# A change to a kernel

A Trainium2 kernel in raw Bass. Each change is traced through the code before it is run; then its result is given, and at the end why.

## The inputs

From the reference program:

~~~python
D_MODEL = 1024
BATCH = 1
SEQ = 256
DEPTH = 1
CTX_LEN = 256
GRID_W = 64
D_CONV = 1024
CONV_W = 3
N_Q_HEADS = 8
N_KV_HEADS = 2
HEAD_DIM = 128
GROUP = N_Q_HEADS // N_KV_HEADS
ROPE_THETA = 10000.0
D_FF = 2816
Q_BLOCK = 128
EPS = 1e-6
N_MOD = 9
Q_W = N_Q_HEADS * HEAD_DIM
KV_W = N_KV_HEADS * HEAD_DIM
PIECE_WIDTHS = (D_CONV, D_CONV, D_CONV, Q_W, KV_W, KV_W, 2 * D_MODEL)
D_IN = int(sum(PIECE_WIDTHS))
SPLITS = tuple(int(s) for s in np.cumsum(PIECE_WIDTHS)[:-1])
N_HEADS = 8
HEAD_DIM_2 = 64
N_KV = 2
GROUP_2 = N_HEADS // N_KV
ROT_DIM = HEAD_DIM_2 // 4
ROPE_THETA_2 = 500000.0
CMP_BLOCK = 32
CMP_STRIDE = 16
CMP_HIDDEN = 4 * HEAD_DIM_2
SEL_BLOCK = 64
SEL_TOPK = 16
WINDOW = 512
N_NSA_BRANCHES = 3
ATTN_WIDTH = N_HEADS * HEAD_DIM_2
KV_WIDTH = N_KV * HEAD_DIM_2
POOL_WIDTH = 512
POOL_WINDOWS = (2, 4, 8, 16)
POOL_GROUP = POOL_WIDTH // len(POOL_WINDOWS)
D_FF_2 = 4 * D_MODEL
IN_WIDTH = sum(IN_SIZES)
NEG_INF = -1e30
FORCE_SCORE = 1e4
def setup_inputs(seed=0):
    out = dict(first_inputs(seed))
    for name, value in second_inputs(seed + 1).items():
        if name != "x":
            out[name + "_2"] = value
    return out
def setup_inputs(seed=0):
    import zlib
    import numpy as np
    out = dict(_drawn_inputs(seed))
    spreads = {}
    factors = {'ctx': 5.715,
     'norm1_g': 3.085,
     'norm3_g': 3.623,
     'q_norm_g': 8.0,
     'k_norm_g': 8.0,
     'cmp_pe_k_2': 64.0,
     'cmp_pe_v_2': 8.0}
    for name, (base, spread) in spreads.items():
        noise = np.random.default_rng([zlib.crc32(name.encode()), seed]).standard_normal(out[name].shape)
        drawn = base * np.exp(spread * noise) if base else spread * noise
        out[name] = __import__('jax').numpy.asarray(drawn.astype(out[name].dtype))
    for name, factor in factors.items():
        out[name] = (out[name] * factor).astype(out[name].dtype)
    return out
~~~

## The kernel

This version passes the check below. Parts that the changes do not touch are left out, as marked.

~~~python
import itertools
from contextlib import ExitStack
import concourse.bass as bass
from concourse import mybir
F32 = mybir.dt.float32
F32R = mybir.dt.float32r
ACT = mybir.ActivationFunctionType
ALU = mybir.AluOpType
AX_X = mybir.AxisListType.X
ds = bass.ds
P = 128
D = 1024
KD = D // P
S = 256
CTX = 256
NB = S + CTX
TT = S // P
# ... lines 18 to 20 left out
SLABS = (8, 8, 6)
# ... lines 22 to 25 left out
C_K = C_Q + HQ * HD
C_V = C_K + HKV * HD
C_GATE = C_V + HKV * HD
N_MOD = 9
MOD_TILES = N_MOD * KD
MOD_ORDER = (1, 0, 2, 3, 4, 5, 6, 7, 8)
# ... lines 32 to 39 stand in the diff
C2_KS = C2_KC + 2 * G2 * DH
C2_KW = C2_KS + 2 * G2 * DH
C2_GATE = C2_KC + 6 * G2 * DH
C2_POOL = C2_GATE + 3 * H2
C2_MERGE = C2_POOL + 512
CB, CS = 32, 16
# ... lines 46 to 58 left out
V_C, V_N1, V_N2, V_N3, V_F1, V_MIX, V_MLP, V_F2 = 0, *(KD * i for i in range(2, 9))
# ... lines 60 to 81 left out
LANDED = 16
def program(nc, a, out):
    with ExitStack() as ctx:
        def sb(name, shape, dt=F32):
            return ctx.enter_context(nc.sbuf_tensor(name, shape, dt))
        def sem(name):
            return ctx.enter_context(nc.semaphore(name))
# ... lines 89 to 95 left out
        h_hi = sb("h_hi", [P, KD, NB], F32R)
        h_lo = sb("h_lo", [P, KD, NB], F32R)
        sq = sb("sq", [P, KD, NB])
        s1 = sb("s1", [P, 2, NB])
        t1 = sb("t1", [P, 2, NB])
        scr = sb("scr", [P, 4 * D])
        cst = sb("cst", [P, K_END])
        ones = sb("ones", [P, P])
        vec = sb("vec", [P, V_END])
# ... lines 105 to 110 stand in the diff
        gate_half = sb("gate_half", [P, 2, KD, 2])
        var = sb("var", [P, 2 * TT])
        root = sb("root", [P, 32])
        rstd = sb("rstd", [P, 32])
        q_scale = sb("q_scale", [P, HQ * TT])
        q_cur = sb("q_cur", [P, 2, S])
# ... lines 117 to 135 left out
        ps_u = ctx.enter_context(nc.psum_tensor("ps_u", [P, 4, 512], F32))
        ps_a = ctx.enter_context(nc.psum_tensor("ps_a", [P, 4, 512], F32))
        sq_flat = sq[:].rearrange("p k n -> p (k n)")
        bm = vec[:, V_BM:V_BM + MOD_TILES]
        pec = vec[:, V_PE:V_END]
        wg = late_w[:, L_WG:L_POOL].rearrange("p (k m) -> p k m", k=KD)
# ... lines 142 to 147 stand in the diff
        q_rows = x[:, :, S:NB]
        k_all = sq[:, 0:2, :]
        v_feat = sq[:, 2:4, :]
        v_tok = sq_flat[:, 4 * NB:6 * NB].rearrange("p (k g d) -> p k g d", k=4, g=HKV)
        y_conv = scr[:, 4 * NB:8 * NB].rearrange("p (m n) -> p m n", m=KD)
        g_conv = wide_scr[:, 0, :].rearrange("p (m n) -> p m n", m=KD)
# ... lines 154 to 162 left out
        cmp_v = s1[:, 0, 0:CS * G2 * NC].rearrange("p (l g c) -> p l g c", l=CS, g=G2)
        cmp_in = (cmp_k, cmp_v)
        g_feat = s1[0:3 * H2, 1, 0:S]
        hid_rows = q_cur[0:G2 * NC, :, :]
        cmp_w = (wide_scr[:], sq[:].rearrange("p (c k) n -> p c (k n)", c=2))
        q2 = x[:, 0:4, S:NB]
        r_ff = q_cur[:, 0, :]
        gates2 = sq[:].rearrange("p m (a n) -> p m a n", a=2)
# ... lines 171 to 179 left out
        def segs(n):
            return [(0, slice(0, S))] if n == S else [(0, slice(0, S)), (1, slice(S, NB))]
# ... lines 182 to 185 left out
        late = sem("late_landed")
        raw_landed = [sem("raw_landed0"), sem("raw_landed1")]
        mod_landed = [sem(f"mod_landed{i}") for i in range(4)]
        cmp_landed = [sem("cmp_k_w_landed"), sem("cmp_v_w_landed")]
        h_ready = sem("w_hi_ready")
        l_ready = sem("w_lo_ready")
# ... lines 192 to 197 stand in the diff
        pad_ready = sem("silu_pad_ready")
        sq_ready = sem("squares_ready")
        sq_sums = sem("squares_summed")
        var_steps = sem("var_steps")
        stat_done = sem("stat_done")
        root_done = sem("root_done")
# ... lines 204 to 213 left out
        gate_ready = sem("gate_ready")
        silu_done = sem("silu_done")
        prod_done = sem("prod_done")
        hh_done = sem("h_hi_done")
# ... lines 218 to 295 left out
        def _(sp):
            def load(pr, k, kcs):
                sp.wait_ge(l_ready, 4 * pr + (2 * k + 2))
                cols = slice(0, kcs * 2 * P)
                sp.dma_start(raw[:, k % 2, cols], a["stream"][2 * pr + k, :, cols]).then_inc(raw_landed[k % 2], LANDED)
            def units(first, count, kcs=KD):
                with sp.Fori(0, count // 2) as p:
                    for j in range(2):
                        load(p, first + j, kcs)
                if count % 2:
                    load(0, first + count - 1, kcs)
            def run(first, end):
                units(first, end - first)
            def mod_load(u, slot):
                sp.dma_start(mod_slots[slot], a["mods"][u]).then_inc(mod_landed[slot], LANDED)
            for u in range(4):
                mod_load(u, u)
            load(0, 0, KD)
            for u in range(4, MOD_FRONT):
# ... lines 315 to 335 stand in the diff
                    ins = sp.dma_start(cmp_w[i][:, c, :], a["cmp_w"][2 * i + c])
                    ins.then_inc(cmp_landed[i], 16)
            run(FIRST["ffn2"], FIRST["ffn2"] + 4)
            sp.wait_ge(drained, FIRST["wout"] + 2)
            cmp_weights(0)
            run(FIRST["ffn2"] + 4, FIRST["kcvc"] - 4)
            units(FIRST["kcvc"] - 4, 4, SLABS[2])
            run(FIRST["kcvc"], FIRST["kcvc"] + 4)
            sp.wait_ge(xl_ready, 4 * KD)
            cmp_weights(1)
            run(FIRST["kcvc"] + 4, UNITS)
            for i in range(4):
                chunks = slice(2 * i, 2 * i + 2)
                sp.wait_ge(x_normed, 2 * i + 2)
                sp.dma_start(out[:, chunks, :], x[:, chunks, 0:S]).then_inc(stored, 16)
            sp.wait_ge(stored, 16 * 4)
        @block.gpsimd
        def _(pool):
            def sums(n, width):
                for kc in range(1, SUMMED):
# ... lines 356 to 358 left out
                    pool.tensor_tensor(sq[:, 0, 0:width], sq[:, 0, 0:width], sq[:, kc, 0:width], ALU.add).then_inc(sq_sums, 1)
            sums(0, NB)
            sums(1, NB)
            for g in range(HKV):
                with pool.Fori(0, 2) as p:
                    for j in range(2):
                        k = FIRST["conv"] + 4 * g + j
                        if j == 0:
                            pool.wait_ge(drained, FIRST["gates"] + 2 + GROUP * (g + 1))
# ... lines 368 to 371 left out
            def pool_group(i):
                w = POOLS[i]
                first = 7 * i
# ... lines 375 to 378 left out
                pool.wait_ge(pool_steps, first + 1)
                width, step = 1, 0
                bufs = (s1[:, 0, :], s1[:, 1, :])
                while width < w:
                    dst, lo = bufs[step % 2], 2 * width - 1
                    prev = p_pad if step == 0 else bufs[(step - 1) % 2]
                    ins = pool.tensor_tensor(dst[:, lo:PAD + S], prev[:, lo:PAD + S], prev[:, lo - width:PAD + S - width], ALU.add)
                    step += 1
                    ins.then_inc(pool_steps, 1)
                    pool.wait_ge(pool_steps, first + 1 + step)
# ... lines 389 to 391 left out
                pool.tensor_tensor(res[:, 0:PAD], sums_w[:, PAD:2 * PAD], cnt, ALU.mult)
                pool.tensor_scalar(res[:, PAD:S], sums_w[:, 2 * PAD:PAD + S], 1.0 / w, None, ALU.mult)\
                    .then_inc(pool_steps, 6 - step)
                pool.wait_ge(pool_steps, first + 7)
                pool.tensor_tensor(pooled[:, i, :], res[:, 0:S], pooled[:, i, :], ALU.subtract).then_inc(pooled_ready, 1)
# ... lines 397 to 408 left out
        def _(act):
# ... lines 410 to 413 left out
            def split(pr, k, half):
                if half == 0:
                    act.wait_ge(raw_landed[k % 2], LANDED * pr + LANDED * (k // 2 + 1))
                act.wait_ge(halves_done, 4 * pr + (2 * k + half + 1))
                cols = slice(half * HALF, (half + 1) * HALF)
                act.activation(w_hi[:, k % 2, cols], raw[:, k % 2, cols], ACT.Copy).then_inc(h_ready, 1)
# ... lines 420 to 424 left out
            def bank(k, t, n=S):
                return ps_u[:, 2 * (k % 2) + t, 0:n]
            act.wait_ge(vec_landed, 16)
            act.wait_ge(pad_ready, 1)
            for i in range(2):
                act.activation(sc_pad[:, :, i], vec[:, V_C + i * KD:V_C + (i + 1) * KD], ACT.Silu).then_inc(pad_ready, 1)
            def token_squares(half):
                for kc in range(4 * half, 4 * half + 4):
                    act.wait_ge(x_landed[half], 16)
                    act.activation(sq[:, kc, :], x[:, kc, :], ACT.Square).then_inc(sq_ready, 1)
# ... lines 435 to 452 left out
            def squares(pr, k, m, n, gain=None):
                act.wait_ge(drained, 2 * pr + (k + 3))
                for t in range(2):
                    if gain is not None:
                        act.activation(sq[:, m + t, S:NB], x[:, m + t, 0:S], ACT.Square, scale=vcol(gain, m + t))
                    act.activation(sq[:, m + t, 0:n], x[:, m + t, 0:n], ACT.Square).then_inc(sq_ready, 1)
            def out_step(pr, k0, i, n, gain=None, last=True, more=True):
                if last and i == 1:
                    prepare_root()
                if last and i in (1, 2):
                    squares(pr, k0 + i - 1, 2 * i - 2, n, gain)
                if last and i == 3:
                    squares(pr, k0 + 2, 4, n, gain)
                    squares(pr, k0 + 3, 6, n, gain)
                elif more:
                    splits(pr, k0 + i + 2)
# ... lines 469 to 477 left out
            act.dma_start(late_w[:], a["late"]).then_inc(late, 16)
            splits(0, 1)
            def swiglu(base, count, n, gain):
                def slab(pr, k, c, chunks, last):
                    with act.Fori(0, chunks // 2) as p:
                        for j in range(2):
                            split(pr + p, k + j + 2, 0)
                            done(pr + p, k + j)
                            act.activation(s1[:, j, 0:n], bank(k + j, 0, n), ACT.Silu).then_inc(silu_done, 1)
                            act.wait_ge(prod_done, c + 2 * p + (j + 1))
                            act.activation(h_hi[:, 2 * p + j, 0:n], t1[:, j, 0:n], ACT.Copy).then_inc(hh_done, 1)
# ... lines 489 to 496 left out
            act.wait_ge(late, 16)
# ... lines 498 to 503 left out
            for t in range(HKV):
                act.activation(s1[:, t, :], bank(k, t, NB), ACT.Square).then_inc(k_squared, 1)
# ... lines 506 to 509 left out
            with act.Fori(0, 2) as p:
                for j in range(2):
# ... lines 512 to 514 left out
                    for t in range(2):
                        act.activation(q_sq[:, 4 * p + (2 * j + t), :], bank(k, t), ACT.Square).then_inc(q_squared, 1)
                    split(p, k + 2, 1)
            def gates(p):
                for j in range(2):
# ... lines 520 to 523 left out
                    act.activation(g_attn[:, 2 * p + j, :], bank(k, 1), ACT.Sigmoid).then_inc(gates_done, 1)
# ... lines 525 to 534 left out
            def head1_hi(h):
                act.wait_ge(pv_done, h + 1)
                act.activation(h_hi[:, h, S:NB], ps_a[:, 2, 0:S], ACT.Copy).then_inc(oh_ready, 1)
            def head1(pr, i, first=False):
# ... lines 539 to 547 left out
                act.activation(s1[:, i % 2, 0:S], bank(k, 0), ACT.Copy).then_inc(cg_copied, 1)
# ... lines 549 to 558 left out
            with act.Fori(0, 2) as p:
                for j in range(2):
                    k = FIRST["bg"] + j
                    split(p, k + 2, 0)
                    for t in range(2):
                        act.wait_ge(y_done, 4 * p + (2 * j + t + 1))
                        act.activation(h_hi[:, 4 * p + (2 * j + t), 0:S], t1[:, t, 0:S], ACT.Copy).then_inc(yh_done, 1)
                    split(p, k + 2, 1)
            head1_hi(HQ - 1)
            with act.Fori(0, 4) as p:
                for j in range(2):
# ... lines 570 to 572 left out
                    act.activation(x_hi[:, 2 * p + j, 0:S], t1[:, j, 0:S], ACT.Copy).then_inc(zh_done, 1)
# ... lines 574 to 643 left out
            with act.Fori(0, 2) as p:
# ... lines 645 to 650 left out
            for i in range(4):
# ... lines 652 to 654 left out
                act.activation(h_hi[:, i, S:NB], mixed[:, i, :], ACT.Copy).then_inc(ph_done, 1)
# ... lines 656 to 659 left out
            for u in range(4):
# ... lines 661 to 666 left out
                act.activation(x_hi[:, 2 * u:2 * u + 2, 0:S], t1[:, 0, :].rearrange("p (m n) -> p m n", m=2), ACT.Copy)\
                   .then_inc(zh_done, 1)
            for i in range(4):
# ... lines 670 to 673 left out
                act.wait_ge(drained, k + 3)
# ... lines 675 to 677 left out
                for t in range(2):
                    act.activation(sq[:, m + t, 0:S], x[:, m + t, 0:S], ACT.Square).then_inc(sq_ready, 1)
            roots(4, 2)
            def relu2(pr, k, c, last):
                with act.Fori(0, 2) as p:
                    for j in range(2):
                        split(pr + p, k + j + 2, 0)
                        for t in range(2):
                            act.wait_ge(relu_done, c - 44 + 4 * p + (2 * j + t + 1))
                            act.activation(t1[:, t, 0:S], s1[:, t, 0:S], ACT.Square).then_inc(prod_done, 1)
                        for t in range(2):
                            act.wait_ge(prod_done, c + 4 * p + (2 * j + t + 1))
                            act.activation(h_hi[:, 4 * p + (2 * j + t), 0:S], t1[:, t, 0:S], ACT.Copy).then_inc(hh_done, 1)
                        split(pr + p, k + j + 2, 1)
                for i in range(4):
                    out_step(pr, k + 4, i, S, None, last, not (last and i >= 2))
            with act.Fori(0, SLABS2 - 1) as s:
                relu2(s * 4, FIRST["ff"], s * 8 + 44, False)
            relu2(0, FIRST["ff"] + 8 * (SLABS2 - 1), 44 + 8 * (SLABS2 - 1), True)
            roots(5, 2)
        @block.vector
        def _(dve):
            dve.memset(ones[:], 1.0).then_inc(ones_ready, 1)
# ... lines 701 to 710 stand in the diff
                cols = slice(half * HALF, (half + 1) * HALF)
                dve.wait_ge(h_ready, 4 * pr + (2 * k + half + 1))
                dve.tensor_tensor(w_lo[:, k % 2, cols], raw[:, k % 2, cols], w_hi[:, k % 2, cols].bitcast(F32),
                                  ALU.subtract).then_inc(l_ready, 1)
            def splits(pr, k):
                split(pr, k, 0)
                split(pr, k, 1)
            def done(pr, k):
                dve.wait_ge(halves_done, 4 * pr + (2 * k + 6))
            def bank(k, t, n=S):
                return ps_u[:, 2 * (k % 2) + t, 0:n]
# ... lines 722 to 729 stand in the diff
                dve.tensor_tensor(mods[:, cols, :], turned_cols, bm[:, cols].unsqueeze(2).broadcast_to([P, KD, 2]), ALU.add)\
                   .then_inc(mods_ready, 1)
                dve.wait_ge(mods_ready, c + 1)
            def scale_of(i, chunk, v):
                dve.scalar_tensor_tensor(am[:, i, :, :], mods[:, chunk * KD:(chunk + 1) * KD, :], 1.0,
                                         vec[:, v:v + KD].unsqueeze(2).broadcast_to([P, KD, 2]), ALU.add, ALU.mult)\
                   .then_inc(scale_ready, 1)
            def gates_of(i, chunk):
                dve.tensor_scalar(gate_half[:, i, :, :], mods[:, chunk * KD:(chunk + 1) * KD, :], 0.5, None, ALU.mult)\
                   .then_inc(gate_ready, 1)
            def spread(n, tiles):
# ... lines 741 to 743 left out
                for t in range(tiles):
                    ins = dve.tensor_scalar(t1[:, 0, t * P:(t + 1) * P], ident, rstd[:, t:t + 1], None, ALU.mult)
                ins.then_inc(diag_done, 1)
            def norm_lo(n, i, width, scale, shift, at=0, held=None, between=None):
                dve.wait_ge(rb_done, n + 1)
                def z(kc):
                    for s, cols in segs(width):
                        spread_cols = slice(at + cols.start, at + cols.stop)
                        ins = dve.scalar_tensor_tensor(sq[:, kc, cols], x[:, kc, cols], scale(kc, s), ps_a[:, 2, spread_cols],
                                                       ALU.mult, ALU.mult)
                    ins.then_inc(z_ready, 1)
                def lo(kc):
                    dve.wait_ge(xh_ready, 8 * i + kc + 1)
                    for s, cols in segs(width):
                        hi = x_hi[:, kc, cols].bitcast(F32)
                        if shift is None:
                            ins = dve.tensor_tensor(x_lo[:, kc, cols], sq[:, kc, cols], hi, ALU.subtract)
                        else:
                            ins = dve.scalar_tensor_tensor(x_lo[:, kc, cols], sq[:, kc, cols],
                                                           mods[:, shift * KD + kc, s:s + 1], hi, ALU.add, ALU.subtract)
# ... lines 764 to 781 left out
            def add_out(pr, k, m, n, gate, b=None):
                done(pr, k)
                b = k if b is None else b
                for t in range(2):
                    for s, cols in segs(n):
                        if gate is None:
                            ins = dve.tensor_tensor(x[:, m + t, cols], bank(b, t, n)[:, cols], x[:, m + t, cols], ALU.add)
                        else:
                            ins = dve.scalar_tensor_tensor(x[:, m + t, cols], bank(b, t, n)[:, cols], gate(m + t, s),
                                                           x[:, m + t, cols], ALU.mult, ALU.add)
                ins.then_inc(drained, 1)
            def out_step(pr, k0, i, n, gate, last=True, more=True):
                hurry = last and more and i >= 2
                if more and not (hurry and i == 3):
                    split(pr, k0 + i + 2, 0)
                add_out(pr, k0 + i, 2 * i, n, gate)
                if hurry and i == 3:
                    split(pr, k0 + i + 1, 1)
                if more and not hurry:
                    split(pr, k0 + i + 2, 1)
            dve.wait_ge(vec_ready, 1)
            spread(0, 4)
            modulation(0, 1, 0)
            scale_of(0, 1, V_N1)
            dve.wait_ge(scale_ready, 1)
            splits(0, 0)
            def after_scales():
                modulation(1, 0, 1)
            norm_lo(0, 0, NB, modulated(0, 1), 0, between=after_scales)
            splits(0, 1)
# ... lines 812 to 848 stand in the diff
                        outs(s * 6, base + 8, False)
                    pairs(0, base + 24, count + 16, SLABS[2])
                    outs(0, base + 24 + SLABS[2], True)
            swiglu(FIRST["ffn1"], 0, NB, 0)
            dve.wait_ge(wg_done, 1)
            dve.tensor_tensor(wg_lo[:], wg, wg_hi[:].bitcast(F32), ALU.subtract).then_inc(wg_ready, 1)
# ... lines 855 to 857 left out
            modulation(7, 7, 0)
            scale_of(2, 7, V_N3)
            modulation(8, 8, 1)
            gates_of(1, 8)
            dve.wait_ge(scale_ready, 3)
            dve.wait_ge(gate_ready, 2)
            k = FIRST["k"]
            split(0, k + 2, 0)
            for t in range(HKV):
                dve.wait_ge(k_squared, t + 1)
                ins = dve.tensor_scalar(k_all[:, t, :], bank(k, t, NB), vcol(V_KG, 0), None, ALU.mult)
                ins.then_inc(drained if t else k_gained, 1)
# ... lines 870 to 872 left out
            dve.tensor_copy(v_feat[:, 0, :], bank(k + 1, 0, NB))
            dve.tensor_copy(v_feat[:, 1, :], bank(k + 1, 1, NB)).then_inc(drained, 1)
# ... lines 875 to 878 left out
            for t in range(8):
                ins = dve.tensor_scalar(t1[:, t // 4, (t % 4) * P:(t % 4 + 1) * P], ident, rstd[:, t:t + 1], None, ALU.mult)
            ins.then_inc(kdiag_done, 1)
            def q_gain(i):
                kq = FIRST["q"] + i
                split(0, kq + 2, 0)
                for t in range(2):
                    dve.wait_ge(q_squared, 2 * i + t + 1)
                    ins = dve.tensor_scalar(q_rows[:, 2 * i + t, :], bank(kq, t), vcol(V_QG, 0), None, ALU.mult)
                ins.then_inc(drained, 1)
# ... lines 889 to 893 left out
            for t in range(HKV):
                dve.wait_ge(krb_done, t + 1)
                dve.tensor_tensor(k_all[:, t, :], k_all[:, t, :], ps_a[:, 2 + t, :], ALU.mult).then_inc(k_normed, 1)
            q_gain(2)
            dve.wait_ge(k_normed, 2)
            for t in range(HKV):
# ... lines 900 to 902 left out
                dve.tensor_tensor(t1[:, 0, 0:S], k_all[:, t, 0:S], cos1, ALU.mult)
                dve.tensor_tensor(t1[:, 1, 0:S], ps_a[:, 2 + t, 0:S], sin1, ALU.mult).then_inc(k_terms, 1)
                dve.wait_ge(k_terms, t + 1)
                dve.tensor_tensor(k_all[:, t, 0:S], t1[:, 0, 0:S], t1[:, 1, 0:S], ALU.add).then_inc(k_ready, 1)
# ... lines 907 to 909 left out
            dve.wait_ge(drained, FIRST["gates"] + 2)
            with dve.Fori(0, 4) as p:
                for j in range(2):
# ... lines 913 to 917 left out
                    dve.tensor_tensor(t1[:, j, S:NB], ps_a[:, 2 + j, 0:S], sin1, ALU.mult).then_inc(q_terms, 1)
                    dve.wait_ge(q_terms, h + 1)
                    dve.wait_ge(gates_done, h + 1)
                    dve.tensor_tensor(q_rows[:, h, :], t1[:, j, 0:S], t1[:, j, S:NB], ALU.add).then_inc(drained, 1)
# ... lines 922 to 925 left out
            dve.tensor_scalar(q_scale[:], rstd[:, 16:32], float(HD) ** -0.5, None, ALU.mult).then_inc(q_scaled, 1)
# ... lines 927 to 934 left out
            def head1(pr, i, first=False):
# ... lines 936 to 941 left out
                for qt in range(TT):
                    dve.tensor_scalar(neg_top[:, qt:qt + 1], top[:, qt:qt + 1], q_scale[:, ds(2 * h + qt, 1)], -1.0,
                                      ALU.mult, ALU.mult).then_inc(nb_ready, 1)
# ... lines 945 to 949 left out
                for qt in range(TT):
                    dve.tensor_scalar(probs[:, qt, :], probs[:, qt, :], inv[:, qt:qt + 1], None, ALU.mult).then_inc(p_ready, 1)
                split(pr, k + 2, 0)
                dve.wait_ge(cg_copied, h + 1)
                dve.tensor_tensor(u_pad[:, 1:S + 1], s1[:, i % 2, 0:S], bank(k, 1), ALU.mult).then_inc(u_ready, 1)
                dve.wait_ge(u_ready, h + 1)
                dve.tensor_scalar(t1[:, 0, 0:S], u_pad[:, 0:S], vcol(V_CONV, h), None, ALU.mult).then_inc(conv_terms, 1)
                dve.wait_ge(conv_terms, 2 * h + 1)
                dve.scalar_tensor_tensor(t1[:, 1, 0:S], u_pad[:, 1:S + 1], vcol(V_CONV + KD, h), t1[:, 0, 0:S],
                                         ALU.mult, ALU.add).then_inc(conv_terms, 1)
                dve.wait_ge(conv_terms, 2 * h + 2)
                dve.scalar_tensor_tensor(y_conv[:, h, :], u_pad[:, 2:S + 2], vcol(V_CONV + 2 * KD, h), t1[:, 1, 0:S],
                                         ALU.mult, ALU.add).then_inc(drained, 1)
# ... lines 963 to 972 left out
            dve.wait_ge(drained, FIRST["bg"] + 2)
            with dve.Fori(0, 2) as p:
                for j in range(2):
# ... lines 976 to 978 left out
                    for t in range(2):
                        m = 4 * p + (2 * j + t)
                        dve.tensor_tensor(t1[:, t, 0:S], y_conv[:, m, :], bank(k, t), ALU.mult).then_inc(y_done, 1)
# ... lines 982 to 985 left out
                    ins.then_inc(drained, 1)
                    split(p, k + 2, 1)
            head1_lo(HQ - 1)
            with dve.Fori(0, 4) as p:
                for j in range(2):
# ... lines 991 to 994 left out
                    dve.tensor_tensor(t1[:, j, 0:S], g_conv[:, m, :], bank(k, 0), ALU.mult).then_inc(merge_terms, 1)
                    dve.tensor_tensor(t1[:, j, S:NB], g_attn[:, m, :], bank(k, 1), ALU.mult).then_inc(merge_terms, 1)
                    dve.wait_ge(merge_terms, 6 * p + (3 * j + 2))
                    dve.tensor_tensor(t1[:, j, 0:S], t1[:, j, 0:S], t1[:, j, S:NB], ALU.add).then_inc(merge_terms, 1)
                    dve.wait_ge(zh_done, m + 1)
                    dve.tensor_tensor(x_lo[:, m, 0:S], t1[:, j, 0:S], x_hi[:, m, 0:S].bitcast(F32), ALU.subtract)\
                       .then_inc(drained, 1)
# ... lines 1002 to 1008 left out
            dve.tensor_scalar(var[:], ps_a[:, 3, 0:2 * TT], 1.0 / D, None, ALU.mult).then_inc(var_steps, 1)
            dve.wait_ge(var_steps, 1)
            dve.tensor_scalar(var[:, 0:TT], var[:, 0:TT], EPS, None, ALU.add).then_inc(var_steps, 1)
# ... lines 1012 to 1019 left out
            for t in range(2):
                for g in range(G2):
                    for j in range(2):
                        rows = slice(j * DH, (j + 1) * DH)
# ... lines 1024 to 1027 left out
                ins.then_inc(cmp_ready if t == 0 else drained, 1)
# ... lines 1029 to 1032 left out
            for b in range(2):
# ... lines 1034 to 1036 left out
                dve.tensor_copy(v2_feat[:, b, :], bank(k + 1 + b, 1)).then_inc(drained, 1)
                split(0, k + 3 + b, 1)
            def rope2(n, rows, bank_cols, cos, sin, dst=None):
# ... lines 1040 to 1044 left out
                dve.tensor_tensor(t1[:, 1, 0:width], bank_cols, sin, ALU.mult).then_inc(rope2_terms, 1)
# ... lines 1046 to 1048 left out
            def queries(g):
                split(0, k + 5 + g, 0)
                dve.wait_ge(kv2_copied, g + 1)
                dve.drain().then_inc(drained, 1)
                split(0, k + 5 + g, 1)
            def pool_in(i):
# ... lines 1055 to 1058 left out
                dve.drain().then_inc(drained, 1)
# ... lines 1060 to 1084 left out
            def maxima(h, first):
# ... lines 1086 to 1090 left out
                dve.tensor_tensor(lo, lo, diag, ALU.add).then_inc(cmp_masked, 1)
                dve.tensor_tensor(hi[:, :, P:2 * P], hi[:, :, P:2 * P], diag, ALU.add).then_inc(cmp_masked, 1)
                dve.tensor_tensor(sc_c[:], ps_a[:, 1, 2 * P:2 * P + TT * 16].rearrange("p (t c) -> p t c", t=TT)[:, :, 0:NC],
                                  cadd, ALU.add).then_inc(cmp_masked, 1)
# ... lines 1095 to 1102 left out
            def scaled(h, r, g):
                dve.wait_ge(exp_done, 2 * HQ + h + 1)
                dve.tensor_tensor(sc_c[:], sc_c[:], cmul, ALU.mult).then_inc(cmp_steps, 1)
                dve.wait_ge(cmp_steps, 2 * h + 1)
                dve.tensor_reduce(total2[:, :, 0], sc_c[:], AX_X, ALU.add).then_inc(cmp_steps, 1)
# ... lines 1108 to 1112 left out
                dve.tensor_tensor(inv2[:], inv2[:], g_head[:, :, :, r + 4 * g], ALU.mult).then_inc(coef_steps, 1)
# ... lines 1114 to 1120 left out
            def head_lo(h, r, g):
                dve.wait_ge(oh_ready, HQ + h + 1)
                rows = slice(g * DH, (g + 1) * DH)
                dve.tensor_tensor(h_lo[rows, r, 0:S], ps_a[rows, 2, 0:S], h_hi[rows, r, 0:S].bitcast(F32), ALU.subtract)\
                   .then_inc(o2_done, 1)
            def head(h, r, g, before, first=False):
# ... lines 1127 to 1133 left out
                dve.tensor_copy(tick[:], eps).then_inc(drained, 1)
# ... lines 1135 to 1150 left out
            for u in range(4):
# ... lines 1152 to 1155 left out
                for t in range(2):
                    dve.tensor_tensor(t1[:, t, :].rearrange("p (m n) -> p m n", m=2), gates2[:, two, t, :],
                                      bank(k, t, NB).rearrange("p (m n) -> p m n", m=2), ALU.mult).then_inc(merge_terms, 1)
                dve.wait_ge(merge_terms, 24 + 3 * u + 2)
                dve.tensor_tensor(t1[:, 0, :], t1[:, 0, :], t1[:, 1, :], ALU.add).then_inc(merge_terms, 1)
                split(0, k + 2, 1)
                dve.wait_ge(zh_done, KD + u + 1)
                dve.tensor_tensor(x_lo[:, two, 0:S], t1[:, 0, :].rearrange("p (m n) -> p m n", m=2),
                                  x_hi[:, two, 0:S].bitcast(F32), ALU.subtract).then_inc(drained, 1)
            dve.wait_ge(x_scaled, 1)
            for i in range(4):
# ... lines 1167 to 1169 left out
                for t in range(2):
                    dve.wait_ge(xh_ready, 8 * 4 + m + t + 1)
                    dve.scalar_tensor_tensor(x_lo[:, m + t, S:NB], x[:, m + t, 0:S], vcol(V_MLP, m + t),
                                             x_hi[:, m + t, S:NB].bitcast(F32), ALU.mult, ALU.subtract).then_inc(xl_ready, 1)
# ... lines 1174 to 1178 left out
            def relu2(pr, k, c, last):
                with dve.Fori(0, 2) as p:
                    for j in range(2):
                        split(pr + p, k + j + 2, 0)
                        done(pr + p, k + j)
                        for t in range(2):
                            dve.scalar_tensor_tensor(s1[:, t, 0:S], bank(k + j, t), 0.0, r_ff, ALU.max, ALU.mult).then_inc(relu_done, 1)
                        for t in range(2):
                            m = 4 * p + (2 * j + t)
                            dve.wait_ge(hh_done, c + m + 1)
                            ins = dve.tensor_tensor(h_lo[:, m, 0:S], t1[:, t, 0:S], h_hi[:, m, 0:S].bitcast(F32), ALU.subtract)
                        ins.then_inc(drained, 1)
                        split(pr + p, k + j + 2, 1)
                for i in range(4):
                    out_step(pr, k + 4, i, S, None, last, not (last and i >= 2))
            with dve.Fori(0, SLABS2 - 1) as s:
# ... lines 1195 to 1198 left out
            for kc in range(KD):
                dve.scalar_tensor_tensor(x[:, kc, 0:S], x[:, kc, 0:S], vcol(V_F2, kc), ps_a[:, 2, 0:S], ALU.mult, ALU.mult)\
                   .then_inc(x_normed, 1)
        @block.tensor
        def _(pe):
            def turn(dst, src, n=P):
                return pe.transpose(dst, src, ident[0:n, 0:n])
            def stat(n, tiles):
                for kc in (*range(SUMMED, KD), 0):
# ... lines 1208 to 1211 left out
                    for t in range(tiles):
                        ins = pe.matmul(ps_a[:, 3, t:t + 1], sq[:, kc, t * P:(t + 1) * P], ones[:, 0:1],
                                        start=(kc == SUMMED and t == 0), stop=(kc == 0 and t == tiles - 1))
                ins.then_inc(stat_done, 1)
            def spread(n, tiles):
                pe.wait_ge(diag_done, n + 1)
                pe.matmul(ps_a[:, 2, 0:tiles * P], ones[:], t1[:, 0, 0:tiles * P], start=True, stop=True).then_inc(rb_done, 1)
            def mod(u, b, quarter, slot, landed, free):
                pe.wait_ge(mod_landed[slot], landed)
                if quarter == 0 and free:
                    pe.wait_ge(mod_turned, free)
                for kc in range(2):
                    for g in range(P // MOD_ROWS):
                        rows = slice(g * MOD_ROWS, (g + 1) * MOD_ROWS)
                        lo = (kc * (P // MOD_ROWS) + g) * MOD_COLS
# ... lines 1227 to 1236 stand in the diff
                span = kcs // parts
                for i in range(kcs):
                    if i in (0, 4):
                        pe.wait_ge(l_ready, 4 * pr + (2 * k + 5 + i // 4))
                    part, kc = divmod(i, span)
                    if ready is not None and part == 0:
# ... lines 1243 to 1255 left out
            def from_h(n):
                return lambda kc, t: (h_hi[:, kc, 0:n], h_lo[:, kc, 0:n])
            def both_h(kc, t):
                cols = slice(t * S, (t + 1) * S)
                return h_hi[:, kc, cols], h_lo[:, kc, cols]
            def normed(i):
                return lambda kc: pe.wait_ge(xl_ready, 8 * i + kc + 1)
            def drained_at(pr, k, per=1, step=1):
                return lambda kc: pe.wait_ge(drained, 2 * pr + (k + step * (kc // per) + 3))
            def swiglu(base, i, n):
                def slab(s, pr, k, chunks):
                    with pe.Fori(0, chunks // 2) as p:
                        for j in range(2):
                            unit(pr + p, k + j, from_x(n), n, ready=normed(i))
                    for o in range(4):
                        unit(pr, k + chunks + o, from_h(n), n, chunks, ready=drained_at(pr, k) if o == 0 else None)
                if n == NB:
                    for k, chunks in ((0, SLABS[0]), (12, SLABS[1]), (24, SLABS[2])):
                        for o in range(chunks + 4):
                            if o < chunks:
# ... lines 1276 to 1289 stand in the diff
                if u == 3:
                    stat(0, 4)
# ... lines 1292 to 1306 stand in the diff
            pe.wait_ge(k_squared, 2)
            pe.wait_ge(mod_turned, N_MOD)
            for t in range(HKV):
                for c in range(4):
                    at = 8 + 4 * t + c
                    ins = pe.matmul(ps_a[:, 1, at:at + 1], s1[:, t, c * P:(c + 1) * P], ones[:, 0:1], start=True, stop=True)
# ... lines 1313 to 1319 left out
            pe.wait_ge(drained, k + 4)
# ... lines 1321 to 1323 left out
            for t in range(HKV):
                pe.matmul(ps_a[:, 2 + t, :], ones[:], t1[:, t, :], start=True, stop=True).then_inc(krb_done, 1)
# ... lines 1326 to 1331 left out
            def q_stat(i):
                pe.wait_ge(q_squared, 2 * i + 2)
                for h in range(2 * i, 2 * i + 2):
                    for t in range(TT):
                        at = 16 + TT * h + t
                        ins = pe.matmul(ps_a[:, 1, at:at + 1], q_sq[:, h, t * P:(t + 1) * P], ones[:, 0:1], start=True, stop=True)
# ... lines 1338 to 1342 left out
            def gates(p, j):
                unit(p, FIRST["gates"] + j, from_x(S))
                if isinstance(p, int) and j == 0:
                    pe.wait_ge(drained, FIRST["gates"] + 2)
# ... lines 1347 to 1350 left out
            with pe.Fori(1, 4) as p:
# ... lines 1352 to 1355 left out
            def scores1(h, j, g, first=False):
                pe.wait_ge(qcur_ready, h + 1)
                if not first:
# ... lines 1359 to 1393 left out
            def branches_ready(kc):
                pe.wait_ge(drained, FIRST["bg"] + kc // 2 + 3)
# ... lines 1396 to 1416 left out
            def hidden(i):
# ... lines 1418 to 1420 left out
                else:
                    pe.wait_ge(drained, k + 3)
# ... lines 1423 to 1427 left out
            def swap_rows(rows, b):
                pe.matmul(ps_a[:, b, 0:rows.shape[-1]], swap2, rows, start=True, stop=True).then_inc(rope2_swapped, 1)
# ... lines 1430 to 1438 left out
            pe.wait_ge(drained, k + 5)
# ... lines 1440 to 1478 left out
            def scores(h, r, g, first=False):
                rows = slice(g * DH, (g + 1) * DH)
# ... lines 1481 to 1489 left out
                pe.matmul(ps_a[:, 0, :], q[1], kk2[rows, :], start=True, stop=True).then_inc(qk_done, 1)
# ... lines 1491 to 1505 left out
            def weighted(h, g):
                rows = slice(g * DH, (g + 1) * DH)
# ... lines 1508 to 1512 left out
                pe.matmul(ps_a[rows, 2, 0:S], vc_tok[:, g, :], q_cur[:, 1, :], start=False, stop=True).then_inc(pv_done, 1)
# ... lines 1514 to 1567 left out
def constants():
# ... lines 1569 to 1580 left out
    for ax, pos in enumerate((tok // 64, tok % 64)):
        ang = (pos.astype(f)[:, None] * inv).astype(f).T
        for half in range(2):
            rows = slice(ax * 2 * n + half * n, ax * 2 * n + (half + 1) * n)
# ... lines 1585 to 1609 left out
def lay_out(i):
    import numpy as np
    f = np.float32
    def rows(w, kc0=0, kcs=KD):
# ... lines 1614 to 1624 left out
    def pair(w0, col0, w1, col1):
        put(rows(w0)[:, :, col0:col0 + P], rows(w1)[:, :, col1:col1 + P])
    def swiglu(w_in, w_out):
        for s, chunks in enumerate(SLABS):
# ... lines 1629 to 1673 left out
    late = np.concatenate(
# ... lines 1675 to 1692 left out
~~~

## The check

Each version is built for the chip and then run in the instruction-level simulator with its race detector on. The run must end, and the outputs must be finite and agree with the reference within bounds. A version can fail by a data race, a semaphore race, a deadlock, NaN or inf, wrong values, a read of memory that it has not written, or a refusal by the build. The simulator fills memory that was never written with NaN and refuses most reads of bytes that still belong to an earlier tile.

## Change 1, to the kernel above

~~~diff
--- before.py
+++ after.py
@@ -32,8 +32,9 @@
 MOD_QUARTERS = 4
 MOD_FRONT = 2 * MOD_QUARTERS
 MOD_RIDE = N_MOD * MOD_QUARTERS - MOD_FRONT
-MOD_LATE = 7
+MOD_SUMMED = 5 * MOD_QUARTERS
 MOD_ROWS = 32
+MOD_BANKS = (0, 1, 2, 0, 1)
 MOD_COLS = KD * MOD_ROWS
 H2, G2, R2H, DH = 8, 2, 4, 64
 C2_KC = H2 * DH
@@ -105,6 +106,7 @@
         late_w = sb("late_w", [P, L_END])
         gg = sb("gg", [P, KD])
         sc_pad = sb("sc_pad", [P, KD, MOD_ROWS])
+        one_col = sb("one_col", [P, 2, MOD_ROWS])
         turned = sb("turned", [P, MOD_COLS])
         mods = sb("mods", [P, MOD_TILES, 2])
         am = sb("am", [P, 3, KD, 2])
@@ -142,6 +144,7 @@
         w_pool = late_w[:, L_POOL:L_W2].rearrange("p (i n) -> p i n", i=4)
         w2c = late_w[:, L_W2:L_END].rearrange("p (i h d) -> p i h d", i=2, h=2)
         mod_slots = (wide_scr[:, 0, :], wide_scr[:, 1, :], scr[:, 0:SLOT], scr[:, SLOT:2 * SLOT])
+        mod_sums = sq[:].rearrange("p (b v k) n -> p b v (k n)", b=2, v=2)
         probs = scr[:, 0:2 * NB].rearrange("p (t n) -> p t n", t=2)
         probs_t = scr[:, 2 * NB:4 * NB].rearrange("p (k n) -> p k n", k=4)
         q_sq = scr[:, 4 * NB:8 * NB].rearrange("p (h n) -> p h n", h=HQ)
@@ -192,6 +195,8 @@
         halves_done = sem("halves_done")
         drained = sem("unit_drained")
         mod_done = sem("mod_unit_done")
+        mod_added = sem("mod_products_added")
+        mod_summed = sem("mod_chunk_summed")
         mod_turned = sem("mod_turned")
         ones_ready = sem("ones_ready")
         vec_ready = sem("vec_ready")
@@ -315,21 +320,22 @@
                 sp.wait_ge(mod_done, u - 3)
                 mod_load(u, u - 4)
             load(0, 1, KD)
-            def riding_load(p, n):
-                sp.wait_ge(mod_done, 4 * p + (MOD_FRONT + n - 3))
-                mod_load(4 * p + (MOD_FRONT + n), n % 4)
-            with sp.Fori(0, MOD_RIDE // 4 - 1) as p:
-                for j in range(4):
-                    load(2 * p, 2 + j, KD)
-                    riding_load(p, j)
-            for n in range(MOD_RIDE - 4, MOD_RIDE):
+            def riding_load(n):
+                if n < 4:
+                    sp.wait_ge(mod_done, MOD_FRONT + n - 3)
+                elif n < MOD_SUMMED + 4:
+                    sp.wait_ge(mod_added, 4 * (n - 3))
+                else:
+                    sp.wait_ge(mod_done, MOD_FRONT + n - MOD_SUMMED - 3)
+                mod_load(MOD_FRONT + n, n % 4)
+            for n in range(MOD_RIDE):
                 load(0, 2 + n, KD)
-                if n == MOD_RIDE - 4:
-                    riding_load(0, n)
+                if n <= MOD_RIDE - 4:
+                    riding_load(n)
             units(2 + MOD_RIDE, 4, SLABS[2])
             units(FIRST["k"], 2)
             for n in range(MOD_RIDE - 3, MOD_RIDE):
-                riding_load(0, n)
+                riding_load(n)
             run(FIRST["k"] + 2, FIRST["ffn2"])
             def cmp_weights(i):
                 for c in range(2):
@@ -701,10 +707,13 @@
             dve.memset(u_pad[:], 0.0).then_inc(l_ready, 4)
             dve.memset(p_pad[:], 0.0).then_inc(drained, 2)
             dve.memset(sc_pad[:], 0.0).then_inc(pad_ready, 1)
+            dve.memset(one_col[:], 0.0).then_inc(ones_ready, 1)
             dve.memset(pc[:], 0.0).then_inc(ones_ready, 1)
             dve.memset(tick[:], 0.0).then_inc(o1_done, 1)
             dve.memset(vc_tok[:], 0.0).then_inc(ones_ready, 1)
-            dve.wait_ge(ones_ready, 3)
+            dve.wait_ge(ones_ready, 4)
+            for v in range(2):
+                dve.memset(one_col[:, v, v:v + 1], 1.0).then_inc(ones_ready, 1)
             def split(pr, k, half):
                 if half == 0:
                     dve.wait_ge(drained, 2 * pr + k)
@@ -722,8 +731,27 @@
             dve.wait_ge(vec_landed, 16)
             dve.tensor_tensor(gg[:], vec[:, V_F1:V_F1 + KD], vec[:, V_MIX:V_MIX + KD], ALU.mult).then_inc(vec_ready, 1)
             turned_cols = turned[:].rearrange("p (t c) -> p t c", c=MOD_ROWS)[:, :, 0:2]
+            def mod_products(n):
+                chunk, quarter = divmod(n, MOD_QUARTERS)
+                dve.wait_ge(mod_landed[n % 4], LANDED * (n // 4 + 3))
+                if quarter == 0 and chunk >= 2:
+                    dve.wait_ge(mod_summed, chunk - 1)
+                w = mod_slots[n % 4].rearrange("p (k c) -> p k c", k=2)
+                for kc in range(2):
+                    for v in range(2):
+                        total_v = mod_sums[:, chunk % 2, v, :]
+                        by = sc_pad[:, 2 * quarter + kc, v:v + 1]
+                        if quarter == 0 and kc == 0:
+                            ins = dve.tensor_scalar(total_v, w[:, kc, :], by, None, ALU.mult)
+                        else:
+                            dve.wait_ge(mod_added, 4 * n + 2 * kc + v - 1)
+                            ins = dve.scalar_tensor_tensor(total_v, w[:, kc, :], by, total_v, ALU.mult, ALU.add)
+                        ins.then_inc(mod_added, 1)
             def modulation(c, chunk, b):
-                dve.wait_ge(mod_done, MOD_QUARTERS * (c + 1))
+                if 2 <= c < 2 + MOD_SUMMED // MOD_QUARTERS:
+                    dve.wait_ge(mod_summed, c - 1)
+                else:
+                    dve.wait_ge(mod_done, MOD_QUARTERS * (c + 1) - (0 if c < 2 else MOD_SUMMED))
                 dve.transpose(turned[:], ps_a[:, b, 0:MOD_COLS]).then_inc(mod_turned, 1)
                 dve.wait_ge(mod_turned, c + 1)
                 cols = slice(chunk * KD, (chunk + 1) * KD)
@@ -812,37 +840,41 @@
             def swiglu(base, count, n, i):
                 def gate(m, s):
                     return gate_half[:, i, m, s:s + 1]
-                def pairs(pr, k, c, count, first=0):
+                def pair(pr, k, c, m, j):
+                    split(pr, k + 2, 0)
+                    dve.wait_ge(silu_done, c + 1)
+                    dve.tensor_tensor(t1[:, j, 0:n], s1[:, j, 0:n], bank(k, 1, n), ALU.mult).then_inc(prod_done, 1)
+                    dve.wait_ge(hh_done, c + 1)
+                    dve.tensor_tensor(h_lo[:, m, 0:n], t1[:, j, 0:n], h_hi[:, m, 0:n].bitcast(F32), ALU.subtract).then_inc(drained, 1)
+                    split(pr, k + 2, 1)
+                def pairs(pr, k, c, count):
                     with dve.Fori(0, count // 2) as p:
                         for j in range(2):
-                            split(pr + p, k + j + 2, 0)
-                            dve.wait_ge(silu_done, c + 2 * p + (j + 1))
-                            dve.tensor_tensor(t1[:, j, 0:n], s1[:, j, 0:n], bank(k + j, 1, n), ALU.mult)\
-                               .then_inc(prod_done, 1)
-                            dve.wait_ge(hh_done, c + 2 * p + (j + 1))
-                            dve.tensor_tensor(h_lo[:, 2 * p + (first + j), 0:n], t1[:, j, 0:n],
-                                              h_hi[:, 2 * p + (first + j), 0:n].bitcast(F32), ALU.subtract).then_inc(drained, 1)
-                            split(pr + p, k + j + 2, 1)
+                            pair(pr + p, k + j, c + 2 * p + j, 2 * p + j, j)
                 def outs(pr, k, last):
                     for o in range(4):
                         out_step(pr, k, o, n, gate, last)
                 if n == NB:
-                    pairs(0, base, count, 4)
-                    modulation(2, 2, 0)
-                    gates_of(0, 2)
-                    pairs(0, base + 4, count + 4, 4, 4)
-                    modulation(3, 3, 1)
-                    dve.wait_ge(gate_ready, 1)
-                    outs(0, base + 8, False)
-                    modulation(4, 4, 2)
-                    scale_of(1, 4, V_N2)
-                    pairs(0, base + 12, count + 8, 4)
-                    modulation(5, 5, 0)
-                    pairs(0, base + 16, count + 12, 4, 4)
-                    modulation(6, 6, 1)
-                    outs(0, base + 20, False)
-                    pairs(0, base + 24, count + 16, SLABS[2])
-                    outs(0, base + 30, True)
+                    at = 0
+                    for chunks in SLABS:
+                        for u in range(chunks + 4):
+                            if u < chunks:
+                                pair(0, base + at + u, count + u, u, u % 2)
+                            else:
+                                if u == chunks and at == 0:
+                                    dve.wait_ge(gate_ready, 1)
+                                out_step(0, base + at + chunks, u - chunks, n, gate, chunks == SLABS[2])
+                            if at + u < MOD_SUMMED:
+                                mod_products(at + u)
+                            c, late = divmod(at + u - 2, MOD_QUARTERS)
+                            if late == MOD_QUARTERS - 1 and 0 <= c < MOD_SUMMED // MOD_QUARTERS:
+                                modulation(2 + c, 2 + c, MOD_BANKS[c])
+                                if c == 0:
+                                    gates_of(0, 2)
+                                if c == 2:
+                                    scale_of(1, 4, V_N2)
+                        at += chunks + 4
+                        count += chunks
                 else:
                     with dve.Fori(0, 2) as s:
                         pairs(s * 6, base, s * 8 + count, SLABS[0])
@@ -1227,10 +1259,19 @@
                         ins = pe.matmul(ps_a[rows, b, 0:MOD_COLS], sc_pad[:, 2 * quarter + kc, :], mod_slots[slot][:, lo:lo + MOD_COLS],
                                         start=(quarter == 0 and kc == 0), stop=(quarter == MOD_QUARTERS - 1 and kc == 1))
                 ins.then_inc(mod_done, 1)
-            def riding(n):
+            def late(n):
                 u = MOD_FRONT + n
                 c = u // MOD_QUARTERS
-                mod(u, 1 if c == N_MOD - 1 else (c - 2) % 3 if c < N_MOD - 2 else 0, u % MOD_QUARTERS, n % 4, LANDED * (n // 4 + 3), c - 1)
+                mod(u, 1 if c == N_MOD - 1 else 0, u % MOD_QUARTERS, n % 4, LANDED * (n // 4 + 3), c - 1)
+            def mod_sum(c):
+                pe.wait_ge(mod_added, 4 * MOD_QUARTERS * (c + 1))
+                pe.wait_ge(mod_turned, c if c >= 3 else 2)
+                for v in range(2):
+                    for g in range(P // MOD_ROWS):
+                        rows = slice(g * MOD_ROWS, (g + 1) * MOD_ROWS)
+                        ins = pe.matmul(ps_a[rows, MOD_BANKS[c], 0:MOD_COLS], one_col[:, v, :],
+                                        mod_sums[:, c % 2, v, g * MOD_COLS:(g + 1) * MOD_COLS], start=(v == 0), stop=(v == 1))
+                ins.then_inc(mod_summed, 1)
             def unit(pr, k, operand, n=S, kcs=KD, ready=None, b=None, lag=2, parts=1):
                 pe.wait_ge(drained, 2 * pr + (k + 3 - lag))
                 b = k % 2 if b is None else b
@@ -1276,14 +1317,15 @@
                                 unit(0, base + k + o, from_x(n), n, ready=normed(i))
                             else:
                                 unit(0, base + k + o, from_h(n), n, chunks, ready=drained_at(0, base + k) if o == chunks else None)
-                            if k + o < MOD_RIDE - MOD_LATE:
-                                riding(k + o)
+                            c, behind = divmod(k + o - 1, MOD_QUARTERS)
+                            if behind == MOD_QUARTERS - 1 and c < MOD_SUMMED // MOD_QUARTERS:
+                                mod_sum(c)
                 else:
                     with pe.Fori(0, 2) as s:
                         slab(s, s * 6, base, SLABS[0])
                     slab(2, 0, base + 24, SLABS[2])
             pe.drain().then_inc(halves_done, 4)
-            pe.wait_ge(ones_ready, 1)
+            pe.wait_ge(ones_ready, 6)
             pe.wait_ge(pad_ready, 3)
             for u in range(MOD_FRONT):
                 mod(u, u // MOD_QUARTERS, u % MOD_QUARTERS, u % 4, LANDED * (u // 4 + 1), 0)
@@ -1292,15 +1334,15 @@
                 if u == 5:
                     spread(0, 4)
             swiglu(FIRST["ffn1"], 0, NB)
-            late_units = iter(range(MOD_RIDE - MOD_LATE, MOD_RIDE))
-            for n in itertools.islice(late_units, 3):
-                riding(n)
+            late_units = iter(range(MOD_SUMMED, MOD_RIDE))
+            for n in itertools.islice(late_units, 4):
+                late(n)
             stat(1, 4)
             for n in itertools.islice(late_units, 2):
-                riding(n)
+                late(n)
             spread(1, 4)
             for n in late_units:
-                riding(n)
+                late(n)
             k = FIRST["k"]
             unit(0, k, from_x(NB), NB, ready=normed(1))
             unit(0, k + 1, from_x(NB), NB)
~~~

### Trace

1. Hunks in order.
 - Constants: `MOD_LATE` goes; `MOD_SUMMED` = 20 and `MOD_BANKS` arrive. MOD_RIDE stays 36 - 8 = 28.
 - New SBUF tensor `one_col` [P, 2, 32]; view `mod_sums` over `sq`; semaphores `mod_added`, `mod_summed`.
 - SP: `riding_load` becomes unrolled, with three kinds of wait.
 - DVE setup: `one_col` memsets on `ones_ready`.
 - DVE: new `mod_products`; `modulation` waits differently.
 - DVE `swiglu`: the NB case is unrolled with products and modulations between units.
 - PE: `riding` becomes `late`; new `mod_sum` into banks 0, 1, 2 of ps_a; waits in `swiglu`, start-up and tail change.

2. `one_col`. The first four increments of `ones_ready` are DVE memsets, then `dve.wait_ge(ones_ready, 4)` precedes the two memsets of `one_col[:, v, v:v + 1]` to 1. PE waits for 6 before any matmul. Column v of `one_col[:, v, :]` is thus one and the other 31 are zero. Initialised and ordered.

3. Arithmetic. A slot holds 2048 floats, read as (k=2, c=1024). The old matmul used `lo = (kc * 4 + g) * 256`, the same layout. `total_v` is 1024 wide: `sq` has 8 × 512 = 4096 floats, cut in four. After 4 quarters × 2 kc, `total_v[p, c]` is the sum of w times `sc_pad[p, 2*quarter+kc, v]`. Then `mod_sum` sums over partitions into row v of each 32-row group, with start at v=0 and stop at v=1. Each group lies in its own quadrant, and the Trainium skill's PSUM page says one `first_mm` clears the bank only in the quadrants written. The values agree with the old product.

4. Are the DVE read-modify-writes ordered? Index i = 2kc + v waits `4 * n + 2 * kc + v - 1`, that is, everything up to i-2, the previous write of the same `total_v`. For n=0, kc=1, v=0 the wait is 1, which is the v=0 product. For n=1, kc=0, v=0 it is 3, covering the n=0, kc=1, v=0 write. That wait is exact.

5. `sq` reuse. Could the first product overwrite z values still needed? `norm_lo` has DVE wait `xh_ready` for each kc, so ACT's reads are over; DVE's own reads precede `xl_ready`, which PE's unit 0 waits for, and `pair` 0 waits on `silu_done` from that unit. At the far end, ACT's `squares` run only in the third slab's outs, after `drained` from position 30, while DVE passes `mod_summed` 5 at position 21. Buffer reuse between chunks waits `mod_summed, chunk - 1`: chunk 2 waits 1, chunk 4 waits 3. Covered by those waits.

6. Banks. `mod_sum(0)` and `mod_sum(1)` wait `mod_turned` 2, after modulations 0 and 1 read banks 0 and 1. `mod_sum(3)` waits 3 (modulation 2, bank 0); `mod_sum(4)` waits 4 (modulation 3, bank 1). `late` chunk 7 waits 6 and chunk 8 waits 7, their banks' last readers. `spread(1, 4)` writes bank 2 after that wait for 6, past modulation 4's read. No conflict among these printed accesses.

7. PE and DVE cadence. PE reaches `mod_sum(0)` after unit 4 (k+o-1 = 3) and needs `mod_added` 16, produced at DVE position 3, which needs unit 3 only. DVE reaches modulation 2 at position 5 (at+u-2 = 3), after PE has issued `mod_sum(0)`. Last: `mod_sum(4)` after unit 20, needing 80 from position 19. Modulation 2 and its gates come before the outs at position 8. These two queues do not block each other.

8. `mod_done` counts. Front units give 8. Summed chunks give none. `modulation(7)` waits 4·8 - 20 = 12 and `modulation(8)` waits 16, met by 4 and 8 late units. Consistent.

9. SP, first trips. n=0..3 wait `mod_done` 5..8, all front units. n=4 waits `mod_added` 4 (product 0, same slot). n=23 waits 80, product 19 at DVE position 19; by then `load(0, 25)` is issued, and position 19 needs splits only up to unit 21. These trips advance.

10. SP, n=24. The guard is `if n <= MOD_RIDE - 4`, so n=24 is included. 24 < MOD_SUMMED + 4 = 24 is false, so the last branch applies: `sp.wait_ge(mod_done, MOD_FRONT + n - MOD_SUMMED - 3)` = 8 + 24 - 20 - 3 = 9. Does anything raise `mod_done` to 9 while SP stands there? Only `mod` increments it in the printed code: eight front calls, then `late(20)`, the first of `late_units`, which PE issues only after `swiglu(FIRST["ffn1"], 0, NB)` returns. In the old code `riding(k + o)` ran for n < 28 - 7 = 21, so n=20 sat inside the slabs at position 20 and met the old wait for 29. That unit has moved out.

11. What has SP issued by then? Weight loads 0..26, the last being `load(0, 2 + 24, KD)`. Loads 27..29 follow in the same loop, and 30..33 in `units(2 + MOD_RIDE, 4, SLABS[2])`. The swiglu has (8+4)+(8+4)+(6+4) = 34 units, 0..33; `units(FIRST["k"], 2)` directly after load 33 agrees with a base of 0. PE's unit 27 waits `l_ready` for its split; DVE's split waits `h_ready`; ACT's split waits `raw_landed[k % 2]` for load 27. SP issues that load only after `mod_done` 9. So PE stops at unit 27 waiting on SP, and SP waits on `late(20)`, seven units later in PE's program.

12. Could load 27 come from elsewhere? The printed weight loads all stand in SP's one stream, and a wait there holds whatever follows. No timing avoids the cycle, since `late(20)` is always after unit 33 on PE.

13. Weighing. The products, sums, banks and aliases hold on the printed lines. The cycle SP (n=24, `mod_done` ≥ 9) → PE `late(20)` → unit 27 → load 27 → SP occurs on every schedule. The forecast is a deadlock in the first feed-forward, before any output is stored.

Verdict before the run: it deadlocks (chance of passing: 3 in 100).

### Result

The version deadlocked.

~~~text
DeadlockException: Deadlock detected!
simulate(): machine quiescent with 10 timeline(s) still parked — deadlock:
  Core 0: ACT waits for SP, SP waits for PE, PE waits for DVE, DVE waits for ACT.
  The program has branches, so an instruction said to be still to come may never run.
  Core 0: ACT is stuck at I-876 (RegisterAlu, just before kernel.py:425): raw_landed1 (Sem107) is 208 and must be >= 224. SP I-169 (DMACopy, kernel.py:305) would add 16, but comes 1 instruction after I-167, where SP is stuck; 9 more instructions would add to it.
  Core 0: SP is stuck at I-167 (DMACopy, kernel.py:315): mod_unit_done (Sem118) is 8 and must be >= 9. PE I-6932 (Matmult, kernel.py:1259) would add 1, but comes 307 instructions after I-6586, where PE is stuck; 7 more instructions would add to it.
  Core 0: PE is stuck at I-6586 (EventSemaphore, just before kernel.py:1290): unit_drained (Sem117) is 27 and must be >= 28. DVE I-2859 (TensorTensor, kernel.py:848) would add 1, but comes 2 instructions after I-2855, where DVE is stuck; 75 more instructions would add to it.
  Core 0: DVE is stuck at I-2855 (TensorTensor, kernel.py:722): w_hi_ready (Sem114) is 54 and must be >= 5
~~~

## Trying a fix

Steps 10 to 12 found this: SP's `mod_unit_done` 8 against 9 is n=24; ACT's `raw_landed1` 208 against 224 is load 27. PE's `unit_drained` 27 against 28 is unit 27's entry wait, before `l_ready`. DVE's cut line holds 54, wanting 55. Load n=24 must move later.

~~~diff
--- before.py
+++ after.py
@@ -331,9 +331,9 @@
             for n in range(MOD_RIDE):
                 load(0, 2 + n, KD)
-                if n <= MOD_RIDE - 4:
+                if n < MOD_RIDE - 4:
                     riding_load(n)
             units(2 + MOD_RIDE, 4, SLABS[2])
             units(FIRST["k"], 2)
-            for n in range(MOD_RIDE - 3, MOD_RIDE):
+            for n in range(MOD_RIDE - 4, MOD_RIDE):
                 riding_load(n)
             run(FIRST["k"] + 2, FIRST["ffn2"])
~~~

Loads 27 to 35 now precede the wait for `mod_done` 9. Loads 34 and 35 need splits only through unit 33, so PE can finish the slabs and run `late(20)`, whose slot was filled at n=20. Loads 24 to 27 then wait for 9 to 12, given by the four late units, and slot 0 still counts nine loads. The remaining risk is a race or wrong value after the first feed-forward, in lines left out. Chance of passing: 88 in 100.

The patched version passed the check.

The pass confirms that no deadlock is left, that values agree and that the detector stays silent in the simulator; the patched version was not run on a chip. It cures the cycle: loads 27 to 35 stand ahead of the wait for 9. It gives up the place of mod load n=24 ahead of weight load 27, so that mod load now issues with the last three. That the last two of these weight loads are 34 and 35 rests on `FIRST["k"]`, whose value is in lines left out. "Load n=24 must move later" is too strong: PE issuing `late(20)` before unit 27 would also supply that count.

## Why change 1 failed

A wait in an in-order stream holds everything behind it, so its last count may not depend on anything queued there. Before the change, `riding(k + o)` issued n = 20 inside the slabs, at position 20, and so supplied the count before load 27 was needed. A chip would hang too (not run); the Trainium skill's page on hangs names unsatisfiable semaphore waits as a cause.

The trace in hindsight. Steps 10 and 11 decided it, and step 12 closed the cycle on every schedule.

Step 11 gives PE's hold at unit 27 as `l_ready`. That wait is in the code, but the reported park is earlier in the same unit, on `drained`, since DVE stops in `pair` 25 and cannot drain unit 25. The cycle is the same, with DVE as a direct link between PE and ACT.

The sums, buffer reuse and bank steps (2 to 7) concern lines that the patched version leaves alone; its passing run supports them in the simulator. Step 8's counts also carry the moved load, since the four late units supply 9 to 12. Step 13's "before any output is stored" fits the park inside the first feed-forward.

To carry over. When work that raises a semaphore is moved later on one engine, recompute for each remaining wait which increment now supplies its last count, and whether that increment depends on anything queued behind the waiter, including the boundary trip that an inclusive guard lets in.
